# A change to a kernel

A Trainium2 kernel in raw Bass. Each change is traced through the code before it is run; then its result is given, and at the end why.

## The inputs

From the reference program:

~~~python
D_MODEL = 1024
BATCH = 1
SEQ = 512
DEPTH = 2
CHUNK = 64
Q_BLOCK = 128
N_MIXERS = 2
N_A = (DEPTH + 1) // 2
N_B = DEPTH // 2
MLA_HEADS = 8
MLA_NOPE = 128
MLA_ROPE = 64
MLA_V = 128
MLA_Q_RANK = 384
MLA_KV_RANK = 256
MLA_IN = MLA_Q_RANK + MLA_KV_RANK + MLA_ROPE
ROPE_THETA = 10000.0
DIFF_HEADS = 8
DIFF_HEAD_DIM = 64
DIFF_V = 2 * DIFF_HEAD_DIM
DIFF_IN = 3 * DIFF_HEADS * 2 * DIFF_HEAD_DIM
D_FF = -(-8 * D_MODEL // (3 * 256)) * 256
ALPHA = (2 * DEPTH) ** 0.25
BETA = (8 * DEPTH) ** -0.25
LN_EPS = 1e-5
RMS_EPS = 1e-6
NEG_BIG = -1e30
N_EVEN = (DEPTH + 1) // 2
N_ODD = DEPTH // 2
D_A = D_MODEL // 2
A_CONV = 3
D_B = D_MODEL // 2
POOL_WINDOWS = (2, 4, 8, 16)
POOL_GROUPS = len(POOL_WINDOWS)
POOL_GC = D_B // POOL_GROUPS
EV_IN = 3 * D_A + D_B
EV_MIX = D_A + D_B
D_C = D_MODEL // 2
HEAD_DIM = 64
H_C = D_C // HEAD_DIM
D_D = D_MODEL // 2
D_CONV = 31
OD_IN = 3 * D_C + H_C + 2 * D_D
OD_MIX = D_C + D_D
D_FF_2 = int(math.ceil((8 * D_MODEL / 3) / 256) * 256)
def setup_inputs(seed=0):
    out = dict(first_inputs(seed))
    for name, value in second_inputs(seed + 1).items():
        if name != "x":
            out[name + "_2"] = value
    return out
def setup_inputs(seed=0):
    import zlib
    import numpy as np
    out = dict(_drawn_inputs(seed))
    spreads = {}
    factors = {'mla_g_q': 8.0,
     'mla_g_kv': 8.0,
     'diff_lam_k1': 8.0,
     'diff_lam_q2': 8.0,
     'diff_g_sub': 23.6,
     'od_forget_b_2': 39.016,
     'od_dw_b_2': 8.0,
     'od_cn_g_2': 6.058,
     'od_cn_b_2': 8.0,
     'ev_pool_scale_2': 3.378}
    for name, (base, spread) in spreads.items():
        noise = np.random.default_rng([zlib.crc32(name.encode()), seed]).standard_normal(out[name].shape)
        drawn = base * np.exp(spread * noise) if base else spread * noise
        out[name] = __import__('jax').numpy.asarray(drawn.astype(out[name].dtype))
    for name, factor in factors.items():
        out[name] = (out[name] * factor).astype(out[name].dtype)
    return out
~~~

## The kernel

This version passes the check below. Parts that the changes do not touch are left out, as marked.

~~~python
import math
from contextlib import ExitStack, contextmanager
import concourse.bass as bass
import numpy as np
from concourse import mybir
F32 = mybir.dt.float32
F32R = mybir.dt.float32r
ALU = mybir.AluOpType
ACT = mybir.ActivationFunctionType
P = 128
S = 512
NB = S // P
D = 1024
KD = D // P
# ... lines 15 to 18 left out
SLOT = 3072
# ... lines 20 to 24 left out
BIG = 3.0e38
# ... lines 26 to 28 left out
TAPS = 31
COUNTS = (D, D // 2, QR, KVR, P)
WINDOWS = (2, 4, 8, 16)
PADC, PADW = TAPS - 1, 16
PCOL, _n = {}, 0
for _name, _w in (("ln_g", 64), ("ln_b", 64), ("g_c", 5), ("g_sub", 1), ("conv_w", 12), ("pool_s", 4),
                  ("dw_w", 4 * TAPS), ("dw_b", 4), ("cn_g", 4), ("cn_b", 4), ("lam", 4), ("f_b", 1)):
# ... lines 36 to 42 left out
NCON = _n
RCOL = {"cos": 0, "sin": S, "mask": 2 * S}
OUT3 = (3072, 3072, 2048)
# ... lines 46 to 52 stand in the diff
for _name, _sizes in STREAM:
    FIRST_UNIT[_name] = _n
    _n += sum(HID) + 8 if _sizes is None else len(_sizes)
# ... lines 56 to 65 left out
def finished(slot, depth):
    return [t for t, k in slot if k == depth[t] - 1]
# ... lines 68 to 70 left out
    def at(self, d=0):
        v = self.n + d
        return v if self.reg is None else self.reg * self.slope + v
    def add(self, k=1):
        self.n += k
@contextmanager
def counted_loop(eng, trips, slopes):
    start = {c: c.n for c in slopes}
    with eng.Fori(0, trips) as it:
        for c, k in slopes.items():
            c.reg, c.slope = it, k
        yield it
    for c, k in slopes.items():
        assert c.n - start[c] == k, (c.n - start[c], k)
        c.n, c.reg = start[c] + trips * k, None
def build(nc, xT, par, con, rcon, w, outT):
    ctx = ExitStack()
    with ctx:
# ... lines 89 to 92 left out
        raw = [sb(f"raw{i}", [P, SLOT]) for i in range(2)]
        whi = [sb(f"whi{i}", [P, SLOT], F32R) for i in range(2)]
        wlo = [sb(f"wlo{i}", [P, SLOT], F32R) for i in range(2)]
        X = sb("X", [P, KD, S])
        XH = sb("XH", [P, KD, S], F32R)
        XL = sb("XL", [P, KD, S], F32R)
# ... lines 99 to 131 left out
                a["Y"] = sb(f"{tag}Y", [P, KD, S], F32, ph)
# ... lines 133 to 136 left out
        CH = sb("CH", [P, 5, S], F32R, ph)
# ... lines 138 to 141 left out
        Cf = sb("Cf", [P, 5, S], F32, cf_stack)
# ... lines 143 to 159 left out
        EY = sb("EY", [P, KD, S], F32, ph)
# ... lines 161 to 164 left out
        EPH = sb("EPH", [P, 4, S], F32R, ph)
        EPL = sb("EPL", [P, 4, S], F32R, ph)
# ... lines 167 to 171 left out
        FO = attention_buffers(ph, "f", 1, True)
# ... lines 173 to 182 left out
        bank = [ctx.enter_context(nc.psum_tensor(f"bank{i}", [P, S], F32)) for i in range(8)]
        par_in = sem("par_in")
        raw_ready = [sem(f"raw_ready{i}") for i in range(2)]
        hi_ready = sem("hi_ready")
        lo_ready = sem("lo_ready")
        dve_split = sem("dve_split")
        w_used = sem("w_used")
        tile_done = sem("tile_done")
        tile_free = sem("tile_free")
# ... lines 192 to 219 left out
        def _(sp):
            chunk = 3 * P
            for k in range(KD):
# ... lines 223 to 230 stand in the diff
            unit = Count()
            unit.add(2)
            def load(src, size):
                s = unit.n % 2
                if unit.n >= 2:
                    sp.wait_ge(lo_ready, unit.at(-1))
                sp.dma_start(raw[s][:, 0:size], src).then_inc(raw_ready[s], 16)
                unit.add()
            def load_all(name, n, size, i0=0):
                with counted_loop(sp, n // 2, {unit: 2}) as it:
                    for j in range(2):
                        load(w[name][bass.ds(it * 2 + (i0 + j), 1), :, 0:size].rearrange("o p n -> (o p) n"), size)
            for name, sizes in STREAM:
                if sizes is None:
# ... lines 245 to 252 stand in the diff
                            load(w[name][i, :, 0:size], size)
            for j in range(KD):
                sp.wait_ge(x_final, 7 * KD + j + 1)
                sp.dma_start(outT[j], X[:, j, :]).then_inc(stored, 16)
            sp.wait_ge(stored, 16 * KD)
        @block.scalar
        def _(act):
            unit, tiles, srcs, auxf, gates, small = (Count() for _ in range(6))
            def split_w(size):
                s = unit.n % 2
                arrived = unit.n // 2 * 16 + 16 * s
                if unit.reg is not None:
                    arrived = unit.reg * 16 + arrived
                act.wait_ge(raw_ready[s], arrived)
                if unit.n >= 2:
                    act.wait_ge(w_used, unit.at(-1))
                act.copy(whi[s][:, 0:size], raw[s][:, 0:size]).then_inc(hi_ready, 1)
                unit.add()
            def split_x(dst, src):
                act.wait_ge(src_ready, srcs.at(1))
                act.copy(dst, src).then_inc(act_hi, 1)
                srcs.add()
            def split_at(dst, src, sem_, value):
                act.wait_ge(sem_, value)
                act.copy(dst, src).then_inc(act_hi, 1)
            def scale_shift(j, norm):
                g, b = pcol("ln_g", KD * norm + j), pcol("ln_b", KD * norm + j)
                act.wait_ge(src_ready, srcs.at(1))
                if norm != LAST_NORM:
                    act.activation(XH[:, j, :], X[:, j, :], ACT.Identity, bias=b, scale=g).then_inc(act_hi, 1)
# ... lines 283 to 287 left out
            def ffn(next_size):
                for half in range(2):
                    n = HID[half]
                    def gu_unit(size, hidden, by_dve=False):
# ... lines 292 to 297 left out
                        if gates.n >= 2:
                            act.wait_ge(tile_free, tiles.at(-2))
# ... lines 300 to 302 left out
                        act.wait_ge(tile_free, tiles.at())
# ... lines 304 to 307 left out
                    with counted_loop(act, (n - 2 - peeled) // 2, {unit: 2, gates: 2, tiles: 4}) as it:
# ... lines 309 to 312 left out
                    for u in range(4):
                        if u < 3:
                            split_w(256 * n)
                        elif half == 0:
                            split_w(2048)
                        elif next_size:
                            split_w(next_size)
                        tiles.add(2)
            def out_projection(next_size, begun=True):
                for size in (OUT3[2], next_size) if begun else (OUT3[1], OUT3[2], next_size):
                    split_w(size)
                tiles.add(8)
            chunk = 3 * P
            for k in range(KD):
                act.wait_ge(first_in[k], 32)
# ... lines 328 to 342 stand in the diff
                act.wait_ge(aux_free, auxf.at(1))
                row = A["L"][i][m][:, 0:(qb + 1) * P]
                act.activation(row, row, ACT.Exp, bias=A["negmax"][:, col:col + 1], scale=-1.0,
# ... lines 346 to 350 left out
            for p in range(4):
                for j in range(8):
                    exp_rows(ML, j % 2, 0, j % 4, j % 2)
                    if j == 1:
                        split_w((2560, 2560, OUT3[0], OUT3[1])[p])
                    if j == 5:
                        auxf.add()
                        split_at(XH[:, 2 * p, :], sq[0][:], aux_free, auxf.at())
# ... lines 359 to 365 left out
                split_at(XH[:, 2 * p + 1, :], sq[1][:], aux_free, auxf.at())
            out_projection(2048)
# ... lines 368 to 371 left out
            tiles.add(3)
            auxf.add()
            def diff_head(s, first, last):
# ... lines 375 to 387 stand in the diff
                    tiles.add(3)
                auxf.add()
            diff_head(0, True, False)
            with counted_loop(act, 3, {unit: 2, tiles: 6, auxf: 28}):
# ... lines 392 to 394 left out
            split_x(XH[:, 7, :], DF["Y"][:, 7, :])
            out_projection(2048)
            layer_norm(1)
            ffn(2048)
# ... lines 399 to 415 stand in the diff
            layer_norm(6)
            def sigmoid(i):
                act.wait_ge(tile_done, tiles.at(2))
                if i:
                    act.wait_ge(tile_free, tiles.at())
# ... lines 421 to 427 left out
            act.wait_ge(tile_free, tiles.at())
# ... lines 429 to 448 left out
                        split_at(XH[:, j, :], FO["Y"][:, j, :], tile_free, tiles.at())
# ... lines 450 to 472 left out
        def _(pool):
            unit, his, whis = Count(), Count(), Count()
            def split_w(size):
                s = unit.n % 2
                pool.wait_ge(hi_ready, whis.at(1))
                pool.tensor_tensor(wlo[s][:, 0:size], raw[s][:, 0:size], whi[s][:, 0:size].bitcast(F32),
                                   ALU.subtract).then_inc(lo_ready, 1)
                unit.add()
                whis.add()
            relayed = Count()
            def relay_split():
                relayed.add()
                pool.wait_ge(dve_split, relayed.at())
                pool.memset(relay[:], 0.0).then_inc(lo_ready, 1)
                unit.add()
            def split_x(dst, src, hi):
                pool.wait_ge(act_hi, his.at(1))
                pool.tensor_tensor(dst, src, hi.bitcast(F32), ALU.subtract).then_inc(act_lo, 1)
                his.add()
# ... lines 492 to 496 left out
            def layer_norm(split=True):
                inverse_root()
                for j in range(KD if split else 0):
                    pool.wait_ge(x_final, finals.at(1))
                    pool.tensor_tensor(XL[:, j, :], X[:, j, :], XH[:, j, :].bitcast(F32), ALU.subtract).then_inc(act_lo, 1)
                    finals.add()
                    his.add()
            def ffn(next_size):
                for half in range(2):
# ... lines 506 to 513 left out
                    with counted_loop(pool, (n - 2 - peeled) // 2, {unit: 2, whis: 2, his: 2}) as it:
                        for j in range(2):
                            split_w(2048)
                            t = bass.ds(it * 2 + (peeled + j), 1)
                            split_x(HL[:, t, :].rearrange("p o n -> p (o n)"), hf[j][:],
                                    HH[:, t, :].rearrange("p o n -> p (o n)"))
                    for j in range(n - 2, n):
                        split_w(2048 if j < n - 1 else 256 * n)
                        split_x(HL[:, j, :], hf[j % 2][:], HH[:, j, :])
                    for u in range(4):
                        if u < 3:
                            split_w(256 * n)
                        elif half == 0:
                            split_w(2048)
                        elif next_size:
# ... lines 529 to 534 left out
            for k in range(KD):
# ... lines 536 to 538 left out
                else:
                    pool.wait_ge(hi_ready, 1)
                pool.tensor_tensor(wlo[0][:, part], raw[0][:, part], whi[0][:, part].bitcast(F32), ALU.subtract)\
# ... lines 542 to 548 stand in the diff
            his.add(5)
            split_w(2560)
            split_w(2560)
            for p in range(4):
                split_w((2560, 2560, OUT3[0], OUT3[1])[p])
                for m in range(2):
                    split_x(XL[:, 2 * p + m, :], sq[m][:], XH[:, 2 * p + m, :])
            def out_projection(next_size, begun=True):
                for size in (OUT3[2], next_size) if begun else (OUT3[1], OUT3[2], next_size):
                    split_w(size)
            out_projection(2048)
# ... lines 560 to 564 left out
            with counted_loop(pool, 3, {unit: 2, whis: 2, vars_: 2}):
                inverse_root()
                split_w(3072)
                inverse_root()
                split_w(3072)
            for j in range(6):
# ... lines 571 to 577 stand in the diff
            out_projection(2048)
            layer_norm()
            ffn(2048)
# ... lines 581 to 593 stand in the diff
            layer_norm()
            split_w(1024)
            for i in range(3):
# ... lines 597 to 599 left out
            for j in range(3):
                split_x(XL[:, j, :], FO["Y"][:, j, :], XH[:, j, :])
            split_w(OUT3[1])
            split_x(XL[:, 3, :], FO["Y"][:, 3, :], XH[:, 3, :])
            inverse_root()
            for j in range(4, KD):
                split_x(XL[:, j, :], FO["Y"][:, j, :], XH[:, j, :])
            out_projection(2048)
# ... lines 608 to 611 left out
        def _(pe):
            unit, tiles, los, aux, ins_, roots, probs = (Count() for _ in range(7))
            last = {b: 0 for b in range(4, 8)}
# ... lines 615 to 621 left out
            def product(out, s, off, xh, xl, start, stop):
                ins = pe.matmul(out, whi[s][:, off:off + P], xh, start=start, stop=False)
                if fresh[0]:
                    ins.then_inc(w_used, 1)
                    fresh[0] = False
                pe.matmul(out, whi[s][:, off:off + P], xl, start=False, stop=False)
                return pe.matmul(out, wlo[s][:, off:off + P], xh, start=False, stop=stop)
# ... lines 629 to 677 stand in the diff
            def from_dve():
                ins_.add()
                pe.wait_ge(norm_in, ins_.at())
            def column_sums(b, col, src, n):
                i = COUNTS.index(n)
                for q in range(NB):
                    ins = pe.matmul(bank[b][:, col + q:col + q + 1], src[:, q * P:(q + 1) * P], inverse[:, i:i + 1],
                                    start=True, stop=True)
                return ins
            def spread(b, src):
                for q in range(NB):
                    ins = pe.matmul(bank[b][:, q * P:(q + 1) * P], src[:, q:q + 1].to_broadcast([P, P]), ident,
                                    start=True, stop=True)
                ins.then_inc(norm_out, 1)
# ... lines 692 to 695 left out
            def layer_norm(T=X, n=KD):
# ... lines 697 to 701 left out
                if T is X:
                    pe.wait_ge(tile_free, tiles.at())
# ... lines 704 to 735 left out
            def aux_claim(b):
                if last[b] > 0:
                    pe.wait_ge(aux_free, aux.at(last[b] - aux.n))
            def aux_end(ins, b):
                ins.then_inc(aux_done, 1)
                aux.add()
                last[b] = aux.n
            def transposes(dst_bank, src, n, ready, value):
                pe.wait_ge(ready, value)
                aux_claim(dst_bank)
                for b in range(n):
                    ins = pe.transpose(bank[dst_bank][:, b * P:(b + 1) * P], src[:, b * P:(b + 1) * P], ident)
                aux_end(ins, dst_bank)
            def steps(s, slot, depth, offset, xh, xl, banks, lag, xbase=None):
                for t, k in slot:
# ... lines 751 to 753 left out
                    ins = product(bank[banks[t]][:], s, offset(t, k), xh[:, kx, :], xl[:, kx, :], k == 0, k == depth[t] - 1)
                    if k == depth[t] - 1:
                        ins.then_inc(tile_done, 1)
                        tiles.add()
            def value_product(A, v, rows, cols, behind):
                pe.wait_ge(aux_free, aux.at(-behind))
                aux_claim(7)
                for kb in range(NB):
                    ins = pe.matmul(bank[7][rows, kb * P:S], v[:, kb, cols], A["PT"][:, kb, kb * P:S],
                                    start=kb == 0, stop=kb == NB - 1)
                aux_end(ins, 7)
            for k in range(KD):
# ... lines 766 to 770 left out
                for t in range(3):
                    ins = product(bank[t][:], 0, (k * 3 + t) * P, XH[:, k, :], XL[:, k, :], k == 0, k == KD - 1)
                    if k == KD - 1:
                        ins.then_inc(tile_done, 1)
# ... lines 775 to 788 left out
            for k in range(KD):
                if k == KD // 2:
                    spread_root(7)
                ins = product(bank[2][:], s, k * P, XH[:, k, :], XL[:, k, :], k == 0, k == KD - 1)
            ins.then_inc(tile_done, 1)
# ... lines 794 to 808 left out
            for p in range(4):
                i = p % 2
                pe.wait_ge(tile_free, tiles.at())
# ... lines 812 to 846 left out
            def diff_head(i, first, last_one):
                pe.wait_ge(tile_free, tiles.at())
# ... lines 849 to 868 left out
                if last_one:
                    together(s, 3, OUT_DIFF[4])
# ... lines 871 to 874 left out
                if not last_one:
                    transposes(6, dVT, NB, tile_free, tiles.at())
# ... lines 877 to 881 left out
            together(begin_together(), 3, range(KD))
            transposes(6, dVT, NB, tile_free, tiles.at())
            diff_head(0, True, False)
            with counted_loop(pe, 3, {unit: 2, tiles: 6, aux: 28, ins_: 2, roots: 2, probs: 8}):
# ... lines 886 to 889 left out
            together(s, 3, OUT_DIFF[-1][:-1])
            spread_root(7)
            out_projection(s, OUT_DIFF[-1][-1:])
            layer_norm()
            ffn()
# ... lines 895 to 901 stand in the diff
            for i in range(4):
                pe.wait_ge(act_lo, los.at(i + 1))
                claim(4)
# ... lines 905 to 911 stand in the diff
            together(begin_together(), 2, range(KD))
            unit_tiles(1, 2)
            for i in range(1, 4):
                unit_tiles(2, GLU_BANKS[i][0])
            unit_tiles(3, 1)
            transposes(6, fVT, NB, tile_free, tiles.at())
            for g in range(4):
# ... lines 919 to 921 left out
                if g == 1:
                    pe.wait_ge(aux_free, aux.at())
                    aux_end(pe.matmul(bank[5][:], ones[:], FO["Y"][:, 4, :], start=True, stop=True), 5)
# ... lines 925 to 927 left out
                pe.wait_ge(tile_free, tiles.at())
# ... lines 929 to 959 left out
        def _(dve):
            tiles, aux, los, steps, exps, gates, outs, roots, smalls = (Count() for _ in range(9))
            def link(ins):
                ins.then_inc(step, 1)
                steps.add()
                dve.wait_ge(step, steps.at())
            def take(op, n=1):
                dve.wait_ge(tile_done, tiles.at(n))
                op().then_inc(tile_free, n)
                tiles.add(n)
# ... lines 970 to 980 left out
            def accumulate(T, j, n):
# ... lines 982 to 984 left out
                elif j < n - 1:
                    dve.tensor_tensor(sqt[:], x, x, ALU.mult).then_inc(step, 1)
# ... lines 987 to 991 left out
                    ins = dve.tensor_tensor(sq[1][:], sq[1][:], sqt[:], ALU.add)
                    if j < n - 2:
                        link(ins)
                    else:
                        ins.then_inc(norm_in, 1)
                        dve.wait_ge(step, steps.at())
                else:
                    dve.tensor_tensor(sqt[:], x, x, ALU.mult).then_inc(norm_in, 1)
            def normalise_tiles(T, n, done):
# ... lines 1001 to 1005 left out
                link(dve.tensor_tensor(nmr, mean, mean, ALU.mult))
                link(dve.scalar_tensor_tensor(var, square, LN_EPS, nmr, ALU.add, ALU.subtract))
# ... lines 1008 to 1010 left out
                dve.scalar_tensor_tensor(nmr, mean, -1.0, root[:], ALU.mult, ALU.mult).then_inc(norm_in, 1)
                def mul(j):
                    dve.tensor_tensor(T[:, j, :], T[:, j, :], bank[6][:], ALU.mult).then_inc(step, 1)
# ... lines 1014 to 1018 left out
                for j in range(n):
                    if j > 0 and j + 1 < n:
# ... lines 1021 to 1033 stand in the diff
                if next_phase:
                    split_unit(FIRST_UNIT[next_phase] + 1, 2048)
            def mean_square_root(b, eps):
# ... lines 1037 to 1039 left out
            def residual(scale):
                for j in range(KD):
# ... lines 1042 to 1048 left out
                    if j < SHIFT_FROM:
                        take(lambda: dve.scalar_tensor_tensor(x, x, scale, bank[b][:], ALU.mult, ALU.add))
                    else:
                        link(dve.scalar_tensor_tensor(x, x, scale, shift[:], ALU.mult, ALU.add))
                        take(lambda: dve.tensor_tensor(x, x, bank[b][:], ALU.add))
                        dve.wait_ge(tile_free, tiles.at())
                        accumulate(X, j, KD)
            def out_projection():
                residual(ALPHA)
            def ffn():
                for half in range(2):
# ... lines 1060 to 1067 left out
                    if half == 0:
                        for j in range(KD):
                            take(lambda: dve.scalar_tensor_tensor(X[:, j, :], X[:, j, :], ALPHA, bank[j % 4][:], ALU.mult, ALU.add))
# ... lines 1071 to 1081 left out
            def normalise(A, i, qb, col):
# ... lines 1083 to 1087 left out
                dve.tensor_scalar(row, row, A["rinv"][:, col:col + 1], None, ALU.mult).then_inc(p_ready, 1)
            def keep_transposed(A, qb):
                n = (qb + 1) * P
                take_aux(lambda: dve.tensor_copy(A["PT"][:, 0:qb + 1, qb * P:n],
# ... lines 1092 to 1101 stand in the diff
            dve.tensor_scalar(gsub[:], pcol("g_sub"), 1.0 - LAMBDA_INIT, None, ALU.mult)
            cosT, sinT, maskT = (rtab[:, RCOL[n]:RCOL[n] + S] for n in ("cos", "sin", "mask"))
            def latent_squares(js, dst):
                for j in js:
                    c = Cf[:, j, :]
                    ins = dve.tensor_tensor((dst if j == js[0] else sqt)[:], c, c, ALU.mult)
                    link(ins)
                    if j > js[0]:
                        ins = dve.tensor_tensor(dst[:], dst[:], sqt[:], ALU.add)
                        if j == js[-1]:
                            ins.then_inc(norm_in, 1)
                        else:
                            link(ins)
            def latents(js, b):
                for j in js:
                    dve.scalar_tensor_tensor(Cf[:, j, :], Cf[:, j, :], pcol("g_c", j), bank[b][:], ALU.mult, ALU.mult)\
                       .then_inc(src_ready, 1)
            def low_latents(js):
                for j in js:
                    dve.wait_ge(act_hi, j + 1)
                    dve.tensor_tensor(CL[:, j, :], Cf[:, j, :], CH[:, j, :].bitcast(F32), ALU.subtract).then_inc(latent_lo, 1)
            for j in range(3):
                copy_tile(Cf[:, j, :], j)
            dve.wait_ge(tile_free, tiles.at())
            latent_squares((0, 1, 2), sq[1])
            copy_tile(Cf[:, 3, :], 3)
            copy_tile(Cf[:, 4, :], 0)
            mean_square_root(5, RMS_EPS)
            dve.wait_ge(tile_free, tiles.at())
# ... lines 1131 to 1140 left out
            dve.wait_ge(tile_free, tiles.at())
            dve.tensor_tensor(KR[:], KR[:], rt[:], ALU.add).then_inc(rope_ready, 1)
            def mla_tile(i, t, ropes):
# ... lines 1144 to 1148 left out
                elif t == 3:
                    dve.wait_ge(rope_ready, ropes)
                    take(lambda: dve.tensor_tensor(rt[:], bank[b][:], sinT, ALU.mult))
                    dve.wait_ge(tile_free, tiles.at())
# ... lines 1153 to 1193 left out
            def scale_head(i, head):
# ... lines 1195 to 1197 left out
                dve.scalar_tensor_tensor(out, dO[i][:], gsub[:], bank[7][:], ALU.mult, ALU.mult).then_inc(src_ready, 1)
            def diff_head(i, h, first, last_one):
# ... lines 1200 to 1224 left out
                dve.tensor_tensor(sqt[:], dO[i][:], dO[i][:], ALU.mult).then_inc(norm_in, 1)
            def combine(j):
# ... lines 1227 to 1232 left out
                dve.scalar_tensor_tensor(p0, p0, DF["rinv"][:, c:c + 1], p1, ALU.mult, ALU.subtract).then_inc(p_ready, 1)
# ... lines 1234 to 1254 left out
            for i in range(4):
                if i:
                    dve.wait_ge(src_ready, pooled + i)
                take(lambda: dve.tensor_copy(eu[0][:, PADW:], bank[i][:]))
                dve.wait_ge(tile_free, tiles.at())
# ... lines 1260 to 1264 left out
                link(dve.scalar_tensor_tensor(EP[:, i, PADW:], src[:, 2 * PADW:], 1.0 / WINDOWS[i], eu[0][:, 2 * PADW:], ALU.mult, ALU.subtract))
                link(dve.tensor_tensor(EP[:, i, 0:PADW], src[:, PADW:2 * PADW], cons[:, CCOL["invcnt"] + 16 * i:CCOL["invcnt"] + 16 * i + 16], ALU.mult))
                dve.tensor_tensor(EP[:, i, 0:PADW], EP[:, i, 0:PADW], eu[0][:, PADW:2 * PADW], ALU.subtract).then_inc(src_ready, 1)
            for i in range(4):
                b = 2 * i % 4
                copy_tile(ec[:], b)
                dve.wait_ge(tile_free, tiles.at())
                take(lambda: dve.tensor_tensor(ez[:, 2:2 + S], bank[b + 1][:], ec[:], ALU.mult))
                dve.wait_ge(tile_free, tiles.at())
                y = EY[:, i, :]
# ... lines 1275 to 1285 stand in the diff
            ffn()
            layer_norm()
            for i in range(4):
                dve.memset(fz[i][:, 0:PADC], 0.0)
            def glu(i):
                dve.wait_ge(gate_done, gates.at(1))
# ... lines 1292 to 1309 stand in the diff
            dve.tensor_scalar(lfu[:], lfe[:], 1.0, None, ALU.add).then_inc(small_dve, 1)
            dve.wait_ge(small_dve, 2)
            link(dve.tensor_scalar(lfd[:], lfu[:], 1.0, None, ALU.subtract))
# ... lines 1313 to 1315 left out
            link(dve.tensor_tensor(lfr[:], lfe[:], lfr[:], ALU.mult))
            smalls.add()
            dve.wait_ge(small_act, smalls.at())
            link(dve.tensor_tensor(lfr[:], lfl[:], lfr[:], ALU.mult))
            link(dve.tensor_tensor(lfi[:], lfi[:], lfe[:], ALU.mult))
            link(dve.tensor_tensor(lfr[:], lfr[:], lfi[:], ALU.add))
            link(dve.tensor_scalar(lfz[:], lfz[:], 0.0, None, ALU.min))
# ... lines 1323 to 1334 stand in the diff
                dve.wait_ge(aux_done, aux.at(1))
                first = BIG
                if qb:
                    first = FO["negmax"][:, 2 + col:3 + col]
                    link(dve.tensor_tensor_reduce(
                        out=FO["L"][i][0][:, 0:n0], in0=bank[b][:, 0:n0], in1=fB[m][:, 0:n0], scale=-HD_SCALE, scalar=BIG,
                        op0=ALU.add, op1=ALU.min, accum_out=first))
                take_aux(lambda: dve.tensor_tensor_reduce(
                    out=FO["L"][i][0][:, n0:n0 + P], in0=bank[b][:, n0:n0 + P], in1=fBD[m][:, qb, :], scale=-HD_SCALE,
# ... lines 1344 to 1353 stand in the diff
                    take_aux(lambda: get_shift(5))
                    dve.wait_ge(aux_free, aux.at())
                    link(dve.tensor_tensor(C[:, 0, :], C[:, 0, :], shift[:], ALU.add))
                    accumulate(C, 0, 4)
                for m in range(2):
                    take_aux(lambda: dve.tensor_scalar(fB[m][:], bank[6 + m][:], -1.0 / HD_SCALE, None, ALU.mult))
# ... lines 1360 to 1362 left out
                for j in range(8):
                    forget_logits(j % 2, j // 4, j % 4, j % 2, 4 + j % 2)
                    if j > 0:
                        normalise(FO, (j - 1) % 2, (j - 1) % 4, (j - 1) % 2)
                    for t in finished(ODD_SLOTS[j], (KD,) * 3) if g < 3 else ():
                        copy_tile((fQ[o], fK[o], fVT)[t][:], t)
                    if j == 5:
# ... lines 1370 to 1376 stand in the diff
                keep_transposed(FO, 3)
                if g < 3:
                    keep_values(fV[o])
                take_aux(lambda: dve.tensor_copy(FO["Y"][64:P, g, :], bank[7][64:P, :]))
                if g:
                    link(dve.tensor_tensor(C[:, g, :], C[:, g, :], shift[:], ALU.add))
                    accumulate(C, g, 4)
            normalise_tiles(C, 4, src_ready)
            los.add(KD)
            out_projection()
            layer_norm("ffn3")
            ffn()
            layer_norm()
def host_layout(inp):
    f = lambda a: np.asarray(a)
    def ktiles(m):
        return m.reshape(m.shape[0] // P, P, m.shape[1]).transpose(1, 0, 2)
    def unit(m, size=None):
        u = ktiles(m).reshape(P, -1)
        return u if size is None or u.shape[1] == size else np.pad(u, ((0, 0), (0, size - u.shape[1])))
    def out3(m):
        return np.stack([unit(m[:, 0:384]), unit(m[:, 384:768]), unit(m[:, 768:1024], 3072)])
    w = {}
    swap = np.r_[32:64, 0:32]
    win = f(inp["mla_w_in"])[0]
    kr = win[:, 640:704]
    w["mla_in"] = np.stack([unit(win[:, 0:384]), unit(np.concatenate([win[:, 384:640], kr, kr], 1)),
                            unit(np.concatenate([kr[:, swap]] * 2, 1), 3072)])
    uq, ukv = f(inp["mla_w_uq"])[0].reshape(QR, 8, 192), f(inp["mla_w_ukv"])[0]
    pairs = []
    for p in range(4):
        a, b = uq[:, 2 * p], uq[:, 2 * p + 1]
        ra, rb = a[:, 128:], b[:, 128:]
        q = np.concatenate([a[:, :128], b[:, :128], ra, rb, ra[:, swap], rb[:, swap]], 1)
        pairs.append(np.concatenate([unit(q), unit(ukv[:, 512 * p:512 * p + 512])], 1))
    w["mla_pair"] = np.stack(pairs)
    w["mla_o"] = out3(f(inp["mla_w_o"])[0])
    ffns = [(f(inp["ffn_w_gu"])[i], f(inp["ffn_w_down"])[i]) for i in range(2)] + \
           [(f(inp["ffn_w_in_2"])[i], f(inp["ffn_w_out_2"])[i]) for i in range(2)]
# ... lines 1416 to 1421 left out
    win = f(inp["diff_w_in"])[0].reshape(KD, P, 3, 8, P).transpose(3, 1, 0, 2, 4)
    w["diff_in"] = win.reshape(8, P, 3072)
    w["diff_o"] = out3(f(inp["diff_w_o"])[0])
# ... lines 1425 to 1433 stand in the diff
    w["od_glu0"], w["od_glu"] = glu[0:1], glu[1:]
    w["od_in"] = win[:, 0:1536].reshape(KD, P, 3, 4, P).transpose(3, 1, 0, 2, 4).reshape(4, P, 3072)
    w["od_o"] = out3(f(inp["od_w_out_2"])[0])
    cols = lambda a: f(a).reshape(-1, P).T
    pad = lambda a: np.pad(f(a).reshape(-1, 1), ((0, P - f(a).size), (0, 0)))
    par = np.concatenate([
        cols(inp["ln_mix_g"]), cols(inp["ln_ffn_g"]), cols(inp["ln_mix_g_2"]), cols(inp["ln_ffn_g_2"]),
        cols(inp["ln_mix_b"]), cols(inp["ln_ffn_b"]), cols(inp["ln_mix_b_2"]), cols(inp["ln_ffn_b_2"]),
        cols(inp["mla_g_q"]), cols(inp["mla_g_kv"]), cols(inp["diff_g_sub"]), cols(inp["ev_conv_w_2"]),
        cols(inp["ev_pool_scale_2"]), cols(inp["od_dw_w_2"]), cols(inp["od_dw_b_2"]), cols(inp["od_cn_g_2"]),
        cols(inp["od_cn_b_2"]), pad(inp["diff_lam_q1"]), pad(inp["diff_lam_k1"]), pad(inp["diff_lam_q2"]),
        pad(inp["diff_lam_k2"]), pad(inp["od_forget_b_2"])], 1)
    assert par.shape == (P, NPAR)
    return w, par
def constants():
    p = np.arange(P)[:, None]
    con = np.zeros((P, NCON), np.float32)
    con[:, CCOL["ident"]:CCOL["ident"] + P] = np.eye(P)
    x = np.arange(S)[None, :]
    hidden = (x - (S - P)) // 64 > p // 64
    con[:, CCOL["dist"]:CCOL["dist"] + S] = np.where(hidden, 1e32, np.abs(p + (S - P) - x))
    con[:, CCOL["causal"]:CCOL["causal"] + P] = np.where(np.arange(P)[None, :] > p, NEG, 0.0)
    for g, win in enumerate(WINDOWS):
        con[:, CCOL["invcnt"] + 16 * g:CCOL["invcnt"] + 16 * g + 16] = 1.0 / np.minimum(np.arange(16) + 1, win)
    con[:, CCOL["slopes"]:CCOL["slopes"] + 8] = -2.0 ** -np.arange(1, 9) / HD_SCALE
# ... lines 1459 to 1478 left out
~~~

## The check

Each version is built for the chip and then run in the instruction-level simulator with its race detector on. The run must end, and the outputs must be finite and agree with the reference within bounds. A version can fail by a data race, a semaphore race, a deadlock, NaN or inf, wrong values, a read of memory that it has not written, or a refusal by the build. The simulator fills memory that was never written with NaN and refuses most reads of bytes that still belong to an earlier tile.

## Change 1, to the kernel above

~~~diff
--- before.py
+++ after.py
@@ -46,7 +46,7 @@
 STREAM = (
     ("mla_in", (3072, 3072, 1024)), ("mla_pair", (2560,) * 4), ("mla_o", OUT3), ("ffn0", None),
     ("diff_in", (3072,) * 8), ("diff_o", OUT3), ("ffn1", None),
-    ("ev_in", (2048,) * 8), ("ev_pool", (512,)), ("ev_o", OUT3), ("ffn2", None),
+    ("ev_in", (2048,) * 6), ("ev_pool", (512,)), ("ev_b", (2048,) * 2), ("ev_o", OUT3), ("ffn2", None),
     ("od_glu0", (2048,)), ("od_f", (1024,)), ("od_glu", (2048,) * 3), ("od_in", (3072,) * 4), ("od_o", OUT3), ("ffn3", None),
 )
 FIRST_UNIT, _n = {}, 0
@@ -223,8 +223,7 @@
                 sp.dma_start(raw[0][:, k * chunk:(k + 1) * chunk], w["mla_in"][0, :, k * chunk:(k + 1) * chunk])\
                   .then_inc(first_in[k], 16)
                 sp.dma_start(X[:, k, :], xT[k]).then_inc(first_in[k], 16)
-                if k == 1:
-                    sp.dma_start(raw[1][:, 0:3072], w["mla_in"][1]).then_inc(raw_ready[1], 16)
+            sp.dma_start(raw[1][:, 0:3072], w["mla_in"][1]).then_inc(raw_ready[1], 16)
             sp.dma_start(parm[:], par).then_inc(par_in, 16)
             sp.dma_start(cons[:], con).then_inc(par_in, 16)
             sp.dma_start(rtab[:], rcon).then_inc(par_in, 16)
@@ -245,8 +244,8 @@
                     for half in range(2):
                         load_all(name + "_gu", HID[half], 2048, HID[0] * half)
                         load_all(f"{name}_d{half}", 4, 256 * HID[half])
-                elif len(sizes) == 8:
-                    load_all(name, 8, sizes[0])
+                elif len(sizes) >= 6:
+                    load_all(name, len(sizes), sizes[0])
                 else:
                     for i, size in enumerate(sizes):
                         if (name, i) not in (("mla_in", 0), ("mla_in", 1)):
@@ -328,15 +327,13 @@
                 act.copy(whi[0][:, k * chunk:(k + 1) * chunk], raw[0][:, k * chunk:(k + 1) * chunk])\
                    .then_inc(first_hi if k < KD - 1 else hi_ready, 1)
             unit.add()
-            split_w(3072)
+            unit.add()
             act.wait_ge(small_pe, 1)
             act.activation(lam[:, 4:6], bank[4][:, 0:2], ACT.Exp).then_inc(small_act, 1)
             small.add()
             split_w(1024)
-            for j in range(3):
-                split_x(CH[:, j, :], Cf[:, j, :])
             split_w(2560)
-            for j in range(3, 5):
+            for j in range(5):
                 split_x(CH[:, j, :], Cf[:, j, :])
             tiles.add(7)
             def exp_rows(A, i, m, qb, col):
@@ -375,13 +372,15 @@
                 for j in range(4):
                     for m in range(2):
                         exp_rows(DF, j % 2, m, j, 2 * (j % 2) + m)
-                    if j == (2 if last else 0):
+                    if j == 0 and not last:
                         split_w(3072)
                     if j > 0:
                         auxf.add()
                     if last:
                         for k in ((0, 1), (2, 3), (4, 5), (6,))[j]:
                             split_x(XH[:, k, :], DF["Y"][:, k, :])
+                        if j == 2:
+                            split_w(OUT3[1])
                 auxf.add()
                 if not last:
                     auxf.add()
@@ -399,17 +398,19 @@
             layer_norm(3)
             unit.add()
             for u in range(1, 8):
-                split_w(2048 if u < 7 else 512)
+                split_w(2048 if u < 6 else (512, 2048)[u - 6])
                 if u == 3:
                     for j in range(4):
                         split_x(EPH[:, j, :], EP[:, j, :])
-            tiles.add(16)
+            tiles.add(12)
+            split_w(2048)
+            for j in range(4):
+                split_at(EPH[:, j, :], EY[:, 4 + j, :], tile_free, tiles.at(4))
+            tiles.add(4)
             split_w(OUT3[0])
+            tiles.add(4)
             for j in range(4):
-                split_at(XH[:, j, :], EY[:, j, :], tile_free, tiles.at())
-            for j in range(4):
-                split_at(XH[:, 4 + j, :], EY[:, 4 + j, :], tile_free, tiles.at(j + 1))
-            tiles.add(4)
+                split_at(XH[:, 4 + j, :], EY[:, j, :], tile_free, tiles.at())
             out_projection(2048, False)
             layer_norm(4)
             ffn(2048)
@@ -542,7 +543,7 @@
                     .then_inc(first_lo if k < KD - 1 else lo_ready, 1)
             unit.add()
             whis.add()
-            split_w(3072)
+            relay_split()
             split_w(1024)
             inverse_root()
             inverse_root()
@@ -571,7 +572,7 @@
                 split_x(XL[:, j, :], DF["Y"][:, j, :], XH[:, j, :])
                 if j == 1:
                     inverse_root()
-                    split_w(OUT3[1])
+            split_w(OUT3[1])
             split_x(XL[:, 6, :], DF["Y"][:, 6, :], XH[:, 6, :])
             inverse_root()
             split_x(XL[:, 7, :], DF["Y"][:, 7, :], XH[:, 7, :])
@@ -581,13 +582,16 @@
             layer_norm()
             relay_split()
             for u in range(1, 8):
-                split_w(2048 if u < 7 else 512)
+                split_w(2048 if u < 6 else (512, 2048)[u - 6])
                 if u == 3:
                     for j in range(4):
                         split_x(EPL[:, j, :], EP[:, j, :], EPH[:, j, :])
+            split_w(2048)
+            for j in range(4):
+                split_x(EPL[:, j, :], EY[:, 4 + j, :], EPH[:, j, :])
             split_w(OUT3[0])
-            for j in range(KD):
-                split_x(XL[:, j, :], EY[:, j, :], XH[:, j, :])
+            for j in range(4):
+                split_x(XL[:, 4 + j, :], EY[:, j, :], XH[:, 4 + j, :])
             out_projection(2048, False)
             layer_norm()
             ffn(2048)
@@ -629,49 +633,51 @@
             def claim(lag):
                 if tiles.n >= lag:
                     pe.wait_ge(tile_free, tiles.at(1 - lag))
-            def tile(s, b, offs, xh, xl, lag=4, wait_x=False):
+            def tile(s, b, offs, xh, xl, lag=4, wait_x=False, first=None):
                 claim(lag)
                 for k, off in enumerate(offs):
                     if wait_x:
                         pe.wait_ge(act_lo, los.at(k + 1))
-                    ins = product(bank[b][:], s, off, xh[:, k, :], xl[:, k, :], k == 0, k == len(offs) - 1)
+                    h, l = first if first and k < 4 else (xh, xl)
+                    ins = product(bank[b][:], s, off, h[:, k, :], l[:, k, :], k == 0, k == len(offs) - 1)
                 ins.then_inc(tile_done, 1)
                 tiles.add()
             def begin_together():
                 s = begin_unit()
                 pe.wait_ge(tile_free, tiles.at())
                 return s
-            def together(s, nt, ks, depth=KD):
+            def together(s, nt, ks, depth=KD, first=(XH, XL)):
                 for k in ks:
+                    xh, xl = first if k < 4 else (XH, XL)
                     pe.wait_ge(act_hi, los.at(k + 1 + LATENTS))
                     for which in (whi, wlo):
                         for t in range(nt):
-                            ins = pe.matmul(bank[t][:], which[s][:, (k * nt + t) * P:(k * nt + t + 1) * P], XH[:, k, :],
+                            ins = pe.matmul(bank[t][:], which[s][:, (k * nt + t) * P:(k * nt + t + 1) * P], xh[:, k, :],
                                             start=k == 0 and which is whi, stop=False)
                             if fresh[0]:
                                 ins.then_inc(w_used, 1)
                                 fresh[0] = False
                     pe.wait_ge(act_lo, los.at(k + 1))
                     for t in range(nt):
-                        ins = pe.matmul(bank[t][:], whi[s][:, (k * nt + t) * P:(k * nt + t + 1) * P], XL[:, k, :],
+                        ins = pe.matmul(bank[t][:], whi[s][:, (k * nt + t) * P:(k * nt + t + 1) * P], xl[:, k, :],
                                         start=False, stop=k == depth - 1)
                         if k == depth - 1:
                             ins.then_inc(tile_done, 1)
                 if ks and ks[-1] == depth - 1:
                     tiles.add(nt)
                     los.add(depth)
-            def unit_tiles(nt, b0, xh=XH, xl=XL, depth=KD):
+            def unit_tiles(nt, b0, xh=XH, xl=XL, depth=KD, first=None):
                 s = begin_unit()
                 for t in range(nt):
-                    tile(s, (b0 + t) % 4, [(k * nt + t) * P for k in range(depth)], xh, xl)
-            def out_projection(s, ks):
-                together(s, 3, ks)
+                    tile(s, (b0 + t) % 4, [(k * nt + t) * P for k in range(depth)], xh, xl, first=first)
+            def out_projection(s, ks, first=(XH, XL)):
+                together(s, 3, ks, first=first)
                 s = begin_unit()
                 for t in range(3):
-                    tile(s, (3, 0, 1)[t], [(k * 3 + t) * P for k in range(KD)], XH, XL)
+                    tile(s, (3, 0, 1)[t], [(k * 3 + t) * P for k in range(KD)], XH, XL, first=first)
                     if t == 0:
                         first_mean()
-                unit_tiles(2, 2)
+                unit_tiles(2, 2, first=first)
             def first_mean():
                 pe.wait_ge(tile_free, tiles.at(1 - SHIFT_FROM))
                 pe.matmul(bank[6][:], ones[:], X[:, 0, :], start=True, stop=True).then_inc(norm_out, 1)
@@ -895,7 +901,7 @@
             layer_norm()
             together(begin_together(), 2, range(KD))
             unit_tiles(2, 2)
-            with counted_loop(pe, 3, {unit: 2, tiles: 4}):
+            with counted_loop(pe, 2, {unit: 2, tiles: 4}):
                 unit_tiles(2, 0)
                 unit_tiles(2, 2)
             s = begin_unit()
@@ -905,7 +911,9 @@
                 product(bank[i][:], s, i * P, EPH[:, i, :], EPL[:, i, :], True, True).then_inc(tile_done, 1)
                 tiles.add()
             los.add(4)
-            out_projection(begin_together(), range(KD))
+            unit_tiles(2, 0)
+            unit_tiles(2, 2)
+            out_projection(begin_together(), range(KD), (EPH, EPL))
             layer_norm()
             ffn()
             layer_norm()
@@ -1021,13 +1029,6 @@
                         mul(j + 1)
                     dve.wait_ge(step, steps.at(-1 if j + 1 < n else 0))
                     dve.tensor_tensor(T[:, j, :], T[:, j, :], bank[7][:], ALU.add).then_inc(done, 1)
-            def split_unit(u, size):
-                s = u % 2
-                dve.wait_ge(raw_ready[s], u // 2 * 16 + 16 * s)
-                dve.wait_ge(w_used, u - 1)
-                link(dve.tensor_copy(whi[s][:, 0:size], raw[s][:, 0:size]))
-                dve.tensor_tensor(wlo[s][:, 0:size], raw[s][:, 0:size], whi[s][:, 0:size].bitcast(F32),
-                                  ALU.subtract).then_inc(dve_split, 1)
             def layer_norm(next_phase=None):
                 normalise_tiles(X, KD, src_ready)
                 los.add(KD)
@@ -1092,10 +1093,19 @@
                                                  bank[6][:, 0:n].rearrange("p (k q) -> p k q", q=P)))
             def keep_values(dst):
                 take_aux(lambda: dve.tensor_copy(dst[:].rearrange("p k d -> p (k d)"), bank[6][:]))
+            def split_unit(u, size):
+                s = u % 2
+                dve.wait_ge(raw_ready[s], u // 2 * 16 + 16 * s)
+                if u > 1:
+                    dve.wait_ge(w_used, u - 1)
+                link(dve.tensor_copy(whi[s][:, 0:size], raw[s][:, 0:size]))
+                dve.tensor_tensor(wlo[s][:, 0:size], raw[s][:, 0:size], whi[s][:, 0:size].bitcast(F32),
+                                  ALU.subtract).then_inc(dve_split, 1)
             for k in range(KD):
                 dve.wait_ge(first_in[k], 32)
                 link(dve.tensor_copy(XH[:, k, :], X[:, k, :]))
                 dve.tensor_tensor(XL[:, k, :], X[:, k, :], XH[:, k, :].bitcast(F32), ALU.subtract).then_inc(x_split, 1)
+            split_unit(1, 3072)
             dve.wait_ge(par_in, 48)
             dve.tensor_tensor(lam[:, 0:2], parm[:, PCOL["lam"]:PCOL["lam"] + 4:2], parm[:, PCOL["lam"] + 1:PCOL["lam"] + 4:2],
                               ALU.mult).then_inc(small_dve, 1)
@@ -1275,11 +1285,11 @@
                 link(dve.tensor_scalar(y, ez[:, 0:S], conv_col(0, i), None, ALU.mult))
                 for k in (1, 2):
                     link(dve.scalar_tensor_tensor(y, ez[:, k:k + S], conv_col(k, i), y, ALU.mult, ALU.add))
-            for i in range(4):
-                take(lambda: dve.tensor_tensor(EY[:, i, :], bank[i][:], EY[:, i, :], ALU.mult))
             los.add(4)
             for i in range(4):
                 take(lambda: dve.tensor_scalar(EY[:, 4 + i, :], bank[i][:], pcol("pool_s", i), None, ALU.mult))
+            for i in range(4):
+                take(lambda: dve.tensor_tensor(EY[:, i, :], bank[i][:], EY[:, i, :], ALU.mult))
             los.add(KD)
             out_projection()
             layer_norm("ffn2")
@@ -1292,18 +1302,18 @@
                 gates.add()
                 take(lambda: dve.tensor_tensor(fz[i][:, PADC:], fsig[:], bank[GLU_BANKS[i][0]][:], ALU.mult), 2)
                 dve.wait_ge(tile_free, tiles.at())
-            tapped = [0] * 4
-            def taps(i, n):
-                y = FO["Y"][:, 4 + i, :]
-                for k in range(tapped[i], tapped[i] + n):
+            taps_left = [(i, k) for i in range(4) for k in range(TAPS)]
+            def taps(n):
+                for _ in range(n):
+                    i, k = taps_left.pop(0)
+                    y = FO["Y"][:, 4 + i, :]
                     wk = pcol("dw_w", 4 * k + i)
                     if k == 0:
                         link(dve.tensor_scalar(y, fz[i][:, 0:S], wk, pcol("dw_b", i), ALU.mult, ALU.add))
                     else:
                         link(dve.scalar_tensor_tensor(y, fz[i][:, k:k + S], wk, y, ALU.mult, ALU.add))
-                tapped[i] += n
             glu(0)
-            taps(0, 7)
+            taps(7)
             take(lambda: dve.tensor_scalar(lfz[:], bank[2][0:8, :], parm[0:8, PCOL["f_b"]:PCOL["f_b"] + 1], None, ALU.add))
             smalls.add(2)
             dve.wait_ge(small_act, smalls.at())
@@ -1323,12 +1333,9 @@
             link(dve.tensor_tensor(lfz[:], lfz[:], lfr[:], ALU.subtract))
             link(dve.memset(lfd[:], 0.0))
             dve.tensor_tensor_scan(cum[:], lfz[:], lfd[:], 0.0, ALU.add, ALU.add).then_inc(cum_ready, 1)
-            glu(1)
-            taps(0, 7)
-            taps(1, 7)
-            glu(2)
-            taps(1, 7)
-            taps(2, 7)
+            for i in (1, 2):
+                glu(i)
+                taps(12)
             glu(3)
             def forget_logits(i, m, qb, col, b):
                 n0 = qb * P
@@ -1344,10 +1351,10 @@
                     scalar=first, op0=ALU.add, op1=ALU.min, accum_out=FO["negmax"][:, col:col + 1]))
             C = FO["Y"][:, 4:8, :]
             for t in range(3):
-                taps(*((2, 7), (3, 8), (3, 7))[t])
+                taps((6, 6, 3)[t])
                 copy_tile((fQ[0], fK[0], fVT)[t][:], 1 + t)
             keep_values(fV[0])
-            left = [TAPS - n for n in tapped]
+            rate = (3, 3, 2, 1)
             for g in range(4):
                 o = (g + 1) % 2
                 if g == 1:
@@ -1370,7 +1377,7 @@
                         take_aux(lambda: dve.tensor_copy(FO["Y"][0:64, g, :], bank[7][0:64, :]))
                     if j > 0:
                         keep_transposed(FO, (j - 1) % 4)
-                    taps(g, left[g] * (j + 1) // 8 - left[g] * j // 8)
+                    taps(min(rate[g], len(taps_left)))
                 normalise(FO, 1, 3, 1)
                 for t in finished(ODD_SLOTS[8], (KD,) * 3) if g < 3 else ():
                     copy_tile((fQ[o], fK[o], fVT)[t][:], t)
@@ -1425,9 +1432,10 @@
     win = f(inp["ev_w_in_2"])[0].reshape(KD, P, 4, 4, P)
     u, b = (win[:, :, i].reshape(KD, P, 2, 2, P).transpose(2, 1, 0, 3, 4).reshape(2, P, 2048) for i in (3, 0))
     cv = win[:, :, 1:3].transpose(3, 1, 0, 2, 4).reshape(4, P, 2048)
-    w["ev_in"] = np.concatenate([u, cv, b])
+    w["ev_in"], w["ev_b"] = np.concatenate([u, cv]), b
     w["ev_pool"] = f(inp["ev_pool_w_2"])[0].transpose(1, 0, 2).reshape(1, P, 512)
-    w["ev_o"] = out3(f(inp["ev_w_out_2"])[0])
+    m = f(inp["ev_w_out_2"])[0]
+    w["ev_o"] = out3(np.concatenate([m[D // 2:], m[:D // 2]]))
     win = f(inp["od_w_in_2"])[0]
     w["od_f"] = unit(win[:, 1536:1664])[None]
     glu = win[:, 1544:2568].reshape(KD, P, 2, 4, P).transpose(3, 1, 0, 2, 4).reshape(4, P, 2048)
~~~

### Trace

1. Hunks in order.
 - `STREAM`: `ev_in` goes from 8 units to 6, then `ev_pool` 1, then the new `ev_b` 2.
 - SP: the `raw[1]` load for `mla_in[1]` moves after all the first-in loads.
 - SP loader: `len(sizes) >= 6` uses `load_all`.
 - ACT start: unit 1 is skipped, and all five `CH` splits follow the 2560 split.
 - ACT `diff_head`: `split_w(OUT3[1])` moves after the splits of `XH` 4 and 5.
 - ACT even mixer: new unit order, pool outputs into `EPH`, gated outputs into `XH[4..7]`.
 - Pool: `relay_split()` for unit 1, and matching reorders.
 - PE: `first` operand pair; loop of 2 trips; `unit_tiles` for `ev_b` after the pool unit.
 - DVE: `split_unit` moved earlier and called for unit 1; pool takes come before gate takes; `taps` becomes one flat list with budgets.
 - Host: `ev_b` array, halves of `ev_o` swapped.

2. Unit 1 on the new path. SP sends `raw[1]` with +16 on `raw_ready[1]`. DVE `split_unit(1, 3072)` has s=1 and waits for `1 // 2 * 16 + 16 * 1` = 16, with no `w_used` wait as u=1. It writes `whi[1]`, links, and writes `wlo[1]` with +1 on `dve_split`. Pool `relay_split` waits for `dve_split` 1 and bumps `lo_ready`. ACT only does `unit.add()`, so `hi_ready` gets no increment, and the relay does not call `whis.add()`. For unit 2 Pool waits for `hi_ready` 2, which is ACT's second copy (1024). Counts agree. SP reloads `raw[1]` for unit 3 only at `lo_ready` 2, after DVE's reads. The name `split_unit` is now defined above its first call; `layer_norm` uses it only later.

3. Can moving the CH splits behind `split_w(2560)` deadlock? That split is unit 3 and waits for `w_used` 2 and `raw_ready[1]` 32. In the printed parts DVE's copies of tiles into `Cf` do not wait for `act_hi`; only `low_latents` does. Some PE lines here (775 to 788) are left out. ACT's `src_ready` waits come later than before, which adds no increment anyone in the printed code needs before unit 2 begins. No cycle shows.

4. The last `diff_head`. ACT at j=2 splits XH 4 and 5, then unit `OUT3[1]`. Pool does XL 0 to 5, then `split_w(OUT3[1])`, then XL 6. Both engines now have the same order: activation splits 4 and 5, weights, split 6. This closes.

5. Even mixer, units. 6+1+2 = 9, the same as 8+1, so slot parity and later `FIRST_UNIT` values hold. `load_all` runs 3 trips of 2. ACT and Pool sizes for u=1..5 are 2048, u=6 is 512, u=7 is 2048, then one more 2048, then `OUT3[0]`. These match the stream. PE: unit 0 together, unit 1, two trips of two units (2 to 5), pool unit 6, units 7 and 8, then the projection. The tiles are 2+2+8+4+4 = 20, as before with 2+2+12+4.

6. Even mixer, buffers. DVE takes 4 `u` tiles, 8 `cv` tiles, 4 pool tiles, 4 gates: PE's order. ACT adds 12, then `split_at(EPH..., tile_free, tiles.at(4))` waits until all four pool tiles have been taken. Taking tile i follows its `tile_done`, so the pool matmuls reading old `EPH`/`EPL` are finished before the overwrite, and `EY[:, 4 + j]` is written. Pool overwrites `EPL` only after the matching `act_hi`. Then +4 and +4 give 20, and XH 4..7 is written once the gates are taken, so the `ev_b` matmuls reading XH are over. PE waits `act_lo` at k+1 in the order EPH 0..3, XH 4..7, which is the order of the splits.

7. Does the contraction still match? k<4 takes (`EPH`, `EPL`), holding EY 4..7, and the host puts `m[D // 2:]` first. k≥4 takes XH 4..7 holding EY 0..3 against `m[:D // 2]`. The expression `first if first and k < 4 else (xh, xl)` selects the same pair in `tile`. Values agree.

8. Can ACT wait for ever here? Unit 8's split needs PE to have begun unit 7, which needs the pool tiles to be taken by DVE; EP's splits sit at u=3, well before. `OUT3[0]` needs unit 8 begun, and that needs its split and DVE takes. No cycle.

9. Flat taps: do 4 × 31 = 124 entries get consumed? `taps(7)` after `glu(0)`: 7. The loop over (1, 2) gives 12 each: 31, exactly channel block 0. `taps((6, 6, 3)[t])`: 46. Each needed `glu(i)` comes first, as block 1 starts after `glu(1)`. Then the g loop calls `taps(min(rate[g], len(taps_left)))` inside `for j in range(8)`, with `rate = (3, 3, 2, 1)`:
 - g=0: 24, total 70; block 1 (62) is complete before g=1 adds the shift to it.
 - g=1: 24, total 94; block 2 (93) is complete.
 - g=2: 16, total 110.
 - g=3: 8, total 118.
 Six entries remain: (3, 25) to (3, 30).

10. Could a left-out line consume those six? The old code's printed calls were 7+7+7+7+7+7+8+7 = 57, i.e. 14, 14, 14, 15 per block, and `left` covered 17, 17, 17, 16 for a total of 124. So no hidden call existed, and an unchanged two-argument call would not fit the new signature. After g=3's j loop the printed lines go to `normalise`, then `C[:, g, :]` plus shift and `accumulate(C, g, 4)`; nothing drains the list and no assertion checks it.

11. Effect. For k=25..30, `fz[3][:, k:k + S]` is never added into `FO["Y"][:, 7, :]`, so those 128 channels lose the six most recent positions of the causal convolution. The sum is finite and initialised at k=0, so no NaN or unwritten read follows. The error enters the mean and variance of all 512 channels in `normalise_tiles(C, 4, src_ready)`; `od_cn_g_2` is scaled by 6.058, so it reaches the output projection strongly.

12. Weighing. The reorders of step 2 to step 8 close on printed counts, apart from the left-out PE lines named in step 3. The tap budget is short by six on every schedule. The forecast is a run that ends with finite outputs that disagree with the reference.

Verdict before the run: it gives wrong values (chance of passing: 4 in 100).

### Result

The version deadlocked.

~~~text
DeadlockException: Deadlock detected!
simulate(): machine quiescent with 64 timeline(s) still parked — deadlock:
  core 0 I-12297: parked on SemWait { wait: SyncWait { sync_type: semaphore, id: 121, ant_name: Some("root_ready"), wait_mode: sem_ge_imm, wait_value: Some(15), wait_reg: None }, receive_overhead_ns: 7 }
  core 0 I-13631: parked on SemWait { wait: SyncWait { sync_type: semaphore, id: 104, ant_name: Some("lo_ready"), wait_mode: sem_ge_reg, wait_value: None, wait_reg: Some("SP_tmp_395") }, receive_overhead_ns: 0 }
  core 0 I-1473: parked on SemWait { wait: SyncWait { sync_type: semaphore, id: 106, ant_name: Some("w_used"), wait_mode: sem_ge_imm, wait_value: Some(93), wait_reg: None }, receive_overhead_ns: 8 }
[cut]
~~~

## Trying a fix

The printed message is cut. `STREAM` puts `ev_in` at units 81 to 86, `ev_pool` 87, `ev_b` 88 and 89, `ev_o` 90 to 92, `ffn2` from 93. With 81 and 82 handled already, `range(1, 8)` covers 83 to 89; the added `split_w(2048)` makes one split too many, in ACT and Pool alike. Thus the last split of `out_projection(2048, False)` is unit 94 and waits for `w_used` 93, unit 93's first product, which follows `layer_norm`. Pool waits behind it, likely withholding the inverse root for `root_ready` 15. Both loops need six passes: four of 2048, 512, 2048; the added split then serves 89. Trimming the loop also puts 512 on unit 87. The short tap budget of step 9 needs a larger last rate.

~~~diff
--- before.py
+++ after.py
@@ -398,6 +398,6 @@
             layer_norm(3)
             unit.add()
-            for u in range(1, 8):
-                split_w(2048 if u < 6 else (512, 2048)[u - 6])
+            for u in range(1, 7):
+                split_w(2048 if u < 5 else (512, 2048)[u - 5])
                 if u == 3:
                     for j in range(4):
@@ -582,6 +582,6 @@
             layer_norm()
             relay_split()
-            for u in range(1, 8):
-                split_w(2048 if u < 6 else (512, 2048)[u - 6])
+            for u in range(1, 7):
+                split_w(2048 if u < 5 else (512, 2048)[u - 5])
                 if u == 3:
                     for j in range(4):
@@ -1355,5 +1355,5 @@
                 copy_tile((fQ[0], fK[0], fVT)[t][:], 1 + t)
             keep_values(fV[0])
-            rate = (3, 3, 2, 1)
+            rate = (3, 3, 2, 2)
             for g in range(4):
                 o = (g + 1) % 2
~~~

ACT and Pool now end the even projection at unit 93, whose split waits for `w_used` 92, given by `ev_o`'s last unit before the norm. The last rate offers 16 taps for the 14 left after 110, and `min` stops the list at 124, before `C[:, 3, :]` is shifted. The odd mixer was never reached, so a race or ordering fault there may still show; the printed counts otherwise close, which makes a pass likely. Chance of passing: 88 in 100.

The patched version passed the check.

The pass confirms that the six-pass loops and the larger last rate together end the deadlock and give agreeing values; the patched version was not run on a chip. The rate alone was not tested. The patch cures the fault and gives up nothing of the change. The unit numbers 81 to 94 rest on `sum(HID)` being 22, from 2816 / 128, and `HID` is left out. That `w_used` 93 stands for unit 93's first product also rests on unit 0 raising no `w_used`; the lines that set `fresh` at the start are left out.

## Why change 1 failed

The rule is the code's own unit count: from one look-ahead split to the next, each engine has to account for exactly the units that `STREAM` lists. Before the change 1 + 1 + 7 matched eight `ev_in` units and `ev_pool`. The change kept nine units, but added a split beside the seven.

For the taps, the budgets have to reach at least 4 × 31 = 124; `left` ensured this before, by taking the rest of `TAPS` per block.

These semaphore waits belong to the program, so a chip would likely hang too (not run).

The trace in hindsight. Step 5 failed. It listed u=1..5, 512, 2048, 2048 for ACT and Pool beside "unit 0 together" on PE, which reads `u` as the unit's index. It did not ask which units `ffn(2048)` and `unit.add()` account for. The printed `elif next_size: split_w(next_size)` in `ffn`, called as `ffn(2048)`, and DVE's `FIRST_UNIT[next_phase] + 1` show that unit 0 is done and unit 1 is the relayed one. Counting 1 + 1 + 7 + 1 = 10 against 9 would have shown it.

Step 8's "No cycle" rested on that numbering, and so did step 12's claim that the reorders close and its forecast of a run that ends. Sizes were wrong as well: the first `ev_b` unit got the 512 split. Step 1 says that `split_unit` moved earlier; the diff moves it later in the file, which does no harm, since it still stands above its first call.

Steps 9 to 11 found a real second fault by count: 118 of 124 taps. The patched version does not have it, as `rate = (3, 3, 2, 2)` allows 16 where 14 remain. The failing run deadlocked first, so no run showed the wrong values.

To carry over. When a change adds or reorders units of a weight stream, count per engine every split from the previous phase's look-ahead to the next, including units handed over by `unit.add()` or a relay, and compare index and size with the stream.
